# Sample-side retention inside the gate phase: where the decayed queries are read from, and the beats at which the sample and chunk steps are issued

A Trainium2 kernel in raw Bass, reviewed for correctness before it was run.

## The reference

~~~python
import math
import jax, jax.numpy as jnp
from jax import lax
import numpy as np
D_MODEL = 1024
BATCH = 1
SEQ = 1024
DEPTH = 1
DEC_BATCH = 8
DEC_SEQ = 8
PAST_LEN = 512
PAGE_SIZE = 128
DIFF_HEADS = 8
DIFF_HEAD_DIM = 64
DIFF_V_DIM = 2 * DIFF_HEAD_DIM
ROT_DIM = DIFF_HEAD_DIM // 4
ROPE_THETA = 500000.0
Q_BLOCK = 128
RET_HEADS = 4
RET_KEY_DIM = 256
RET_VALUE_DIM = 512
RET_THETA = 10000.0
RET_CHUNK = 128
FFN_HIDDEN = ((8 * D_MODEL // 3 + 255) // 256) * 256
NORM_EPS = 1e-5
NEG_INF = -1e30
DIFF_QK_W = DIFF_HEADS * 2 * DIFF_HEAD_DIM
DIFF_V_W = DIFF_HEADS * DIFF_V_DIM
RET_QK_W = RET_HEADS * RET_KEY_DIM
RET_V_W = RET_HEADS * RET_VALUE_DIM
IN_WIDTHS = (DIFF_QK_W, DIFF_QK_W, DIFF_V_W, RET_QK_W, RET_QK_W, RET_V_W, RET_V_W, D_MODEL, D_MODEL)
IN_W = sum(IN_WIDTHS)
kernel_name = "hybrid_diffattn_retention_decode_step"
F32 = jnp.float32
def rms_norm(x, g):
    xf = x.astype(F32)
    y = xf * lax.rsqrt(jnp.mean(xf * xf, axis=-1, keepdims=True) + NORM_EPS)
    return (y * g.astype(F32)).astype(x.dtype)
def rms_plain(xf):
    return xf * lax.rsqrt(jnp.mean(xf * xf, axis=-1, keepdims=True) + NORM_EPS)
def partial_rope(x, pos):
    half = ROT_DIM // 2
    freqs = jnp.exp(-math.log(ROPE_THETA) * jnp.arange(half, dtype=F32) * (2.0 / ROT_DIM))
    ang = pos[:, None] * freqs[None, :]
    cos = jnp.cos(ang)[None, :, None, None, :]
    sin = jnp.sin(ang)[None, :, None, None, :]
    xf = x.astype(F32)
    x1 = xf[..., :half]
    x2 = xf[..., half:ROT_DIM]
    out = jnp.concatenate([x1 * cos - x2 * sin, x2 * cos + x1 * sin, xf[..., ROT_DIM:]], axis=-1)
    return out.astype(x.dtype)
def ret_rotate(x, pos):
    half = RET_KEY_DIM // 2
    angle = jnp.exp(-math.log(RET_THETA) * jnp.linspace(0.0, 1.0, half, dtype=F32))
    ang = pos[:, None] * angle[None, :]
    cos = jnp.cos(ang)[None, :, None, :]
    sin = jnp.sin(ang)[None, :, None, :]
    xf = x.astype(F32).reshape(x.shape[:-1] + (half, 2))
    xe, xo = xf[..., 0], xf[..., 1]
    out = jnp.stack([xe * cos - xo * sin, xo * cos + xe * sin], axis=-1).reshape(x.shape)
    return out.astype(x.dtype)
def project_in(xn, w_in, pos):
    B, T = xn.shape[:2]
    splits = [int(s) for s in np.cumsum(IN_WIDTHS)[:-1]]
    qa, ka, va, qr, kr, vr, gr, gate_a, gate_b = jnp.split(xn @ w_in, splits, axis=-1)
    qa = partial_rope(qa.reshape(B, T, DIFF_HEADS, 2, DIFF_HEAD_DIM), pos)
    ka = partial_rope(ka.reshape(B, T, DIFF_HEADS, 2, DIFF_HEAD_DIM), pos)
    va = va.reshape(B, T, DIFF_HEADS, DIFF_V_DIM)
    qr = ret_rotate(qr.reshape(B, T, RET_HEADS, RET_KEY_DIM), pos)
    kr = ret_rotate(kr.reshape(B, T, RET_HEADS, RET_KEY_DIM), pos) * (RET_KEY_DIM ** -0.5)
    vr = vr.reshape(B, T, RET_HEADS, RET_VALUE_DIM)
    return qa, ka, va, qr, kr, vr, gr, gate_a, gate_b
def diff_scores(q, k, v, mask, lam):
    s = jnp.einsum('bqhcd,bkhcd->bhcqk', q, k).astype(F32) * (DIFF_HEAD_DIM ** -0.5)
    s = jnp.where(mask[None, None, None], s, NEG_INF)
    p = jax.nn.softmax(s, axis=-1)
    w = p[:, :, 0] - lam * p[:, :, 1]
    return jnp.einsum('bhqk,bkhe->bqhe', w.astype(v.dtype), v)
def diff_attn_prompt(q, k, v, lam):
    B, T = q.shape[:2]
    nb = T // Q_BLOCK
    qb = q.reshape(B, nb, Q_BLOCK, DIFF_HEADS, 2, DIFF_HEAD_DIM).swapaxes(0, 1)
    kpos = jnp.arange(T)
    def one_block(args):
        qi, bi = args
        qpos = bi * Q_BLOCK + jnp.arange(Q_BLOCK)
        return diff_scores(qi, k, v, qpos[:, None] >= kpos[None, :], lam)
    ob = lax.map(one_block, (qb, jnp.arange(nb)))
    return ob.swapaxes(0, 1).reshape(B, T, DIFF_HEADS, DIFF_V_DIM)
def diff_attn_sample(q, k_new, v_new, k_cache, v_cache, page_table, lam):
    DB, T = q.shape[:2]
    k_past = k_cache[page_table].reshape(DB, -1, DIFF_HEADS, 2, DIFF_HEAD_DIM)
    v_past = v_cache[page_table].reshape(DB, -1, DIFF_HEADS, DIFF_V_DIM)
    P = k_past.shape[1]
    k_all = jnp.concatenate([k_past, k_new], axis=1)
    v_all = jnp.concatenate([v_past, v_new], axis=1)
    mask = jnp.concatenate([jnp.ones((T, P), bool), jnp.tril(jnp.ones((T, T), bool))], axis=1)
    return diff_scores(q, k_all, v_all, mask, lam)
def ret_chunk(S, q, k, v, log_gamma):
    C = q.shape[1]
    idx = jnp.arange(C, dtype=F32)
    rel = idx[:, None] - idx[None, :]
    decay = jnp.where(rel >= 0, jnp.exp(log_gamma[:, None, None] * jnp.maximum(rel, 0.0)), 0.0)
    qk = jnp.einsum('bihd,bjhd->bhij', q, k) * decay[None]
    o = jnp.einsum('bhij,bjhe->bihe', qk, v)
    q_dec = jnp.exp((idx[:, None] + 1.0) * log_gamma[None, :])
    o = o + jnp.einsum('bihd,bhde->bihe', q * q_dec[None, :, :, None], S)
    k_dec = jnp.exp((C - 1.0 - idx)[:, None] * log_gamma[None, :])
    S_new = jnp.exp(C * log_gamma)[None, :, None, None] * S + jnp.einsum('bjhd,bjhe->bhde', k * k_dec[None, :, :, None], v)
    return S_new, o
def retention_prompt(q, k, v, log_gamma):
    B, T = q.shape[:2]
    nc = T // RET_CHUNK
    def chunks(x):
        return x.astype(F32).reshape((B, nc, RET_CHUNK) + x.shape[2:]).swapaxes(0, 1)
    S0 = jnp.zeros((B, RET_HEADS, RET_KEY_DIM, RET_VALUE_DIM), F32)
    S, o = lax.scan(lambda S, c: ret_chunk(S, c[0], c[1], c[2], log_gamma), S0, (chunks(q), chunks(k), chunks(v)))
    return S, o.swapaxes(0, 1).reshape(B, T, RET_HEADS, RET_VALUE_DIM)
def merge_out(oa, orr, gr, gate_a, gate_b, b_gate, subln_g, lam_init, w_pa, w_pb, w_o):
    B, T = oa.shape[:2]
    dtype = gr.dtype
    a = (rms_plain(oa.astype(F32)) * subln_g.astype(F32) * (1.0 - lam_init)).reshape(B, T, DIFF_V_W).astype(dtype)
    r = rms_plain(orr.astype(F32)).reshape(B, T, RET_V_W).astype(dtype) * jax.nn.silu(gr)
    ba, bb = jnp.split(b_gate, 2)
    m = jax.nn.sigmoid(gate_a + ba) * (a @ w_pa) + jax.nn.sigmoid(gate_b + bb) * (r @ w_pb)
    return m @ w_o
def swiglu(x, w_gu, w_down):
    g, u = jnp.split(x @ w_gu, 2, axis=-1)
    return (jax.nn.silu(g) * u) @ w_down
def setup_inputs(seed: int = 0) -> dict:
    key = jax.random.key(seed)
    ks = jax.random.split(key, 24)
    n_pages = PAST_LEN // PAGE_SIZE
    n_used = DEC_BATCH * n_pages
    n_phys = n_used + n_used // 4
    page_table = jax.random.permutation(ks[0], n_phys)[:n_used].reshape(DEC_BATCH, n_pages).astype(jnp.int32)
    def nrm(k, shape, scale):
        return scale * jax.random.normal(k, shape, F32)
    return {
        "x_prompt": nrm(ks[1], (BATCH, SEQ, D_MODEL), 1.0),
        "x_sample": nrm(ks[2], (DEC_BATCH, DEC_SEQ, D_MODEL), 1.0),
        "cache_k": nrm(ks[3], (DEPTH, n_phys, PAGE_SIZE, DIFF_HEADS, 2, DIFF_HEAD_DIM), 1.0),
        "cache_v": nrm(ks[4], (DEPTH, n_phys, PAGE_SIZE, DIFF_HEADS, DIFF_V_DIM), 1.0),
        "state_ret": nrm(ks[5], (DEPTH, DEC_BATCH, RET_HEADS, RET_KEY_DIM, RET_VALUE_DIM), 0.5),
        "page_table": page_table,
        "norm_mix_g": 1.0 + nrm(ks[6], (DEPTH, D_MODEL), 0.02),
        "w_in": nrm(ks[7], (DEPTH, D_MODEL, IN_W), D_MODEL ** -0.5),
        "b_gate": nrm(ks[8], (DEPTH, 2 * D_MODEL), 0.02),
        "lambda_q1": nrm(ks[9], (DEPTH, DIFF_HEAD_DIM), 0.1),
        "lambda_k1": nrm(ks[10], (DEPTH, DIFF_HEAD_DIM), 0.1),
        "lambda_q2": nrm(ks[11], (DEPTH, DIFF_HEAD_DIM), 0.1),
        "lambda_k2": nrm(ks[12], (DEPTH, DIFF_HEAD_DIM), 0.1),
        "subln_g": 1.0 + nrm(ks[13], (DEPTH, DIFF_V_DIM), 0.02),
        "w_pa": nrm(ks[14], (DEPTH, DIFF_V_W, D_MODEL), DIFF_V_W ** -0.5),
        "w_pb": nrm(ks[15], (DEPTH, RET_V_W, D_MODEL), RET_V_W ** -0.5),
        "w_o": nrm(ks[16], (DEPTH, D_MODEL, D_MODEL), D_MODEL ** -0.5),
        "norm_ffn_g": 1.0 + nrm(ks[17], (DEPTH, D_MODEL), 0.02),
        "w_gu": nrm(ks[18], (DEPTH, D_MODEL, 2 * FFN_HIDDEN), D_MODEL ** -0.5),
        "w_down": nrm(ks[19], (DEPTH, FFN_HIDDEN, D_MODEL), FFN_HIDDEN ** -0.5),
        "norm_final_g": 1.0 + nrm(ks[20], (D_MODEL,), 0.02),
    }
def reference(x_prompt, x_sample, cache_k, cache_v, state_ret, page_table,
              norm_mix_g, w_in, b_gate, lambda_q1, lambda_k1, lambda_q2, lambda_k2,
              subln_g, w_pa, w_pb, w_o, norm_ffn_g, w_gu, w_down, norm_final_g):
    T_p = x_prompt.shape[1]
    T_s = x_sample.shape[1]
    past = page_table.shape[1] * cache_k.shape[2]
    pos_p = jnp.arange(T_p, dtype=F32)
    pos_s = jnp.arange(T_s, dtype=F32) + past
    log_gamma = jnp.log(1.0 - jnp.exp2(-5.0 - jnp.arange(RET_HEADS, dtype=F32)))
    hp, hs = x_prompt, x_sample
    kp_l, vp_l, sp_l, ks_l, vs_l, ss_l = [], [], [], [], [], []
    for l in range(DEPTH):
        lam_init = 0.8 - 0.6 * math.exp(-0.3 * l)
        lam = (jnp.exp(jnp.sum(lambda_q1[l].astype(F32) * lambda_k1[l].astype(F32)))
               - jnp.exp(jnp.sum(lambda_q2[l].astype(F32) * lambda_k2[l].astype(F32))) + lam_init)
        xn = rms_norm(hp, norm_mix_g[l])
        qa, ka, va, qr, kr, vr, gr, g_a, g_b = project_in(xn, w_in[l], pos_p)
        oa = diff_attn_prompt(qa, ka, va, lam)
        s_p, orr = retention_prompt(qr, kr, vr, log_gamma)
        hp = hp + merge_out(oa, orr, gr, g_a, g_b, b_gate[l], subln_g[l], lam_init, w_pa[l], w_pb[l], w_o[l])
        hp = hp + swiglu(rms_norm(hp, norm_ffn_g[l]), w_gu[l], w_down[l])
        kp_l.append(ka)
        vp_l.append(va)
        sp_l.append(s_p.astype(x_prompt.dtype))
        xn = rms_norm(hs, norm_mix_g[l])
        qa, ka, va, qr, kr, vr, gr, g_a, g_b = project_in(xn, w_in[l], pos_s)
        oa = diff_attn_sample(qa, ka, va, cache_k[l], cache_v[l], page_table, lam)
        s_s, orr = ret_chunk(state_ret[l].astype(F32), qr.astype(F32), kr.astype(F32), vr.astype(F32), log_gamma)
        hs = hs + merge_out(oa, orr, gr, g_a, g_b, b_gate[l], subln_g[l], lam_init, w_pa[l], w_pb[l], w_o[l])
        hs = hs + swiglu(rms_norm(hs, norm_ffn_g[l]), w_gu[l], w_down[l])
        ks_l.append(ka)
        vs_l.append(va)
        ss_l.append(s_s.astype(state_ret.dtype))
    y_prompt = rms_norm(hp, norm_final_g)
    y_sample = rms_norm(hs, norm_final_g)
    return (y_prompt, y_sample, jnp.stack(kp_l), jnp.stack(vp_l), jnp.stack(sp_l),
            jnp.stack(ks_l), jnp.stack(vs_l), jnp.stack(ss_l))
_drawn_inputs = setup_inputs
def setup_inputs(seed=0):
    import zlib
    import numpy as np
    out = dict(_drawn_inputs(seed))
    spreads = {}
    factors = {'b_gate': 8.0,
     'lambda_q1': 8.0,
     'lambda_k1': 8.0,
     'subln_g': 6.538,
     'norm_ffn_g': 4.284,
     'norm_final_g': 2.957}
    for name, (base, spread) in spreads.items():
        noise = np.random.default_rng([zlib.crc32(name.encode()), seed]).standard_normal(out[name].shape)
        drawn = base * np.exp(spread * noise) if base else spread * noise
        out[name] = __import__('jax').numpy.asarray(drawn.astype(out[name].dtype))
    for name, factor in factors.items():
        out[name] = (out[name] * factor).astype(out[name].dtype)
    return out
~~~

## The kernel before

This version passed the check below.

Parts that the change does not touch are left out, as marked.

~~~python
import math
from contextlib import ExitStack
import numpy as np
import concourse.bass as bass
from concourse import mybir
F = mybir.dt.float32
R = mybir.dt.float32r
I32 = mybir.dt.int32
BF = mybir.dt.bfloat16
ALU = mybir.AluOpType
ACT = mybir.ActivationFunctionType
AX = mybir.AxisListType
D = 1024
TP = 1024
DB, DS = 8, 8
TS = DB * DS
T = TP + TS
NT = TP // 128 + 1
SAMPLE = NT - 1
KD = D // 128
PAST, PAGE = 512, 128
NPG = PAST // PAGE
N_PHYS = 40
DH, DHD, DV = 8, 64, 128
RH, RK, RV = 4, 256, 512
CH = 128
NC = TP // CH
FFN = 2816
NEG = -1e30
EPS = 1e-5
LAM_INIT = 0.8 - 0.6 * math.exp(-0.3 * 0)
WN = 512
N_TM = 14
N_FM = 8
N_GU = FFN // 256
DOWN_K = [8, 8, 6]
CHUNKS = [(0, 384), (384, 384), (768, 320)]
RING = 6
QA, KA, VA, QR, KR, VR = 0, 1024, 2048, 3072, 4096, 5120
PW = N_TM * WN
G_R, G_A, G_B = 0, 2048, 3072
W_TM, W_FM = 0, N_TM
W_PA = W_FM + N_FM
W_PB = W_PA + 2
W_O = W_PB + 4
W_GU = W_O + 2
W_DN = W_GU + N_GU
N_W = W_DN + 2 * len(DOWN_K)
W_NK = [KD] * W_DN + [k for k in DOWN_K for _ in range(2)]
PAIRS = FFN // 128
HT, HC = T // 2, T // 4
SLOTS = KD
FRONT = 3
OPERANDS = {True: ("A11", "A12", "A21", "A22"), False: ("A11", "S2", "A12", "S3", "S1", "A22", "S4")}
V_STEPS = {True: ("g", "h"), False: ("u2", "c11", "g", "u3", "c22", "u4", "c21", "h1", "c12", "g2", "h")}
S_STEPS = {True: ("sig",), False: ("p1", "sig", "sig2")}
V_LAST = ("g0", "h0", "g1", "h1", "g", "h")
S_LAST = ("sig0", "sig1", "sig")
# ... lines 59 to 74 left out
N_OPERANDS = operand(PAIRS)
DN_PART = [(0, 2), (2, 3), (3, NT)]
LAST_ORDER = [*range(NT - 4), SAMPLE, *range(NT - 4, NT - 1)]
def dn_place(w, t):
    return banks_before(w) + (LAST_ORDER.index(t) if w == N_W - 1 else t)
BY_DVE = [5, 6, 7]
PIECES = 2 * KD - len(BY_DVE) - 4
# ... lines 82 to 112 left out
def hybrid_layer(nc, x_prompt, x_sample, cache_k, cache_v, state_ret, page_table, norm_mix_g, w_in, b_gate,
# ... lines 114 to 118 left out
    sb = lambda name, shape, dt=F, st=ctx: st.enter_context(nc.sbuf_tensor(name, shape, dt))
    sem = lambda name: ctx.enter_context(nc.semaphore(name))
    proj = nc.dram_tensor("proj", [T, PW], F).ap()
    gates = nc.dram_tensor("gates", [4 * D, T], F).ap()
    a_t = nc.dram_tensor("a_t", [D, T], F).ap()
    r_t = nc.dram_tensor("r_t", [2 * D, T], F).ap()
    h_t = nc.dram_tensor("h_t", [FFN, T], F).ap()
# ... lines 126 to 172 left out
    psum = ctx.enter_context(nc.psum_tensor("psum", [128, 8, 512], F))
# ... lines 174 to 427 left out
    X_GROUPS = [1, 2, NT - 3]
# ... lines 429 to 482 left out
    VR_I = 5
    G_TM = 0
# ... lines 485 to 612 left out
    NQ = TP // 128
    STEPS = DH * NQ
# ... lines 615 to 618 left out
    HALF = TP // 2
    VR_UNITS = 4 * NT
    G_VR = 2 * NT * VR_I
    SB_, TB, XB, VB = 0, 4, 5, 6
# ... lines 623 to 663 left out
    X_AT = {}
# ... lines 665 to 671 left out
    X_LAST = ("O", 2 * DH - 1)
    X_ORDER = [("K", 0), ("Q", 0)] + [X_AT[n] for n in range(STEPS) if n in X_AT] + [X_LAST]
    X_LOADS = [x for x in X_ORDER if x[0] != "O"]
# ... lines 675 to 678 left out
    AHEAD, TAIL = 12, 6
    N_GROUPS = VR_UNITS * KD
# ... lines 681 to 692 left out
    UNITS_OF = {n: [u for u in range(VR_UNITS) if unit_beat(u) == n] for n in range(-1, STEPS + 1)}
# ... lines 694 to 1027 left out
    W_KR, W_VR = 6, 10
    G_KR = NT * W_KR
    DEC_AHEAD, DEC_BEAT = 8, 35
    assert DEC_AHEAD + DEC_BEAT * DB == VR_UNITS * KD
    ST, SN, PT_, BM, BQ = 0, 1, 2, 4, 5
    PAGES_OUT = NPG + 1
# ... lines 1034 to 1390 left out
    KT = RK // 128
    VT = RV // 128
    CHB = RH * NC
    BT, BO, BU, BR, BG, BN, BA = 0, 1, 2, 3, 4, 6, 7
    ROWS = 4 * N_FM
    LAG, BEAT = 4 * 24, 21
    G_FM = banks_before(W_FM)
# ... lines 1398 to 1419 left out
    nr_gate = gain[:, 512:768].rearrange("p (b n) -> p b n", b=VT)
    nqk_t = gain[:, 768:1024].rearrange("p (k n) -> p k n", n=TS)
    np_t = gain[0:TS, 768:896]
    n_qdec = gain[:, 1024:1088]
# ... lines 1424 to 1465 left out
    ns_stored = [sem(f"ns_stored{s}") for s in range(4)]
    nt_full = sem("nt_full")
    nt_read = sem("nt_read")
    nq_ready = sem("nq_ready")
    nqk_full = sem("nqk_full")
    np_ready = sem("np_ready")
# ... lines 1472 to 1481 left out
    def row_bank(c):
        return BN if c == CHB - 1 else BR
    def gate_holder(q):
        return max(v for v in range(3 * ROWS - 3) if gate_bank(v) == gate_bank(q))
    def chunk_kg(c):
        return LAG + BEAT * c
    QUAD_BANKS = (BO, BR, BN, BA)
    QUAD_AT = {}
# ... lines 1490 to 1493 left out
    STORE_AT = {at + 8 + 2 * j: (n // 2, j) for at, n in QUAD_AT.items() if n % 2 for j in range(4)}
    RELOAD_AT = {at + 9: (g + 1, j) for at, (g, j) in STORE_AT.items()}
    HIGH_AT = [3, 6, 15, 16, 18, 20, 22]
    LOW_AT = [5, 8, 17, 18, 20, 22, 23]
    LOAD_AT = {11: 3, 13: 4, 20: 5, 22: 6, 23: 7}
# ... lines 1499 to 1577 left out
                    if (row, x) == (0, 9):
                        load_own_keys(0)
                    if 24 * row + x in STORE_AT:
                        store_state(*STORE_AT[24 * row + x])
                    if 24 * row + x in RELOAD_AT:
                        load_state(*RELOAD_AT[24 * row + x])
                    if (r, x) == (3, 1) and g + 1 < 2 * RH:
                        load_own_keys(g + 1)
                        load_own_values(g + 1)
                    if row % 8 == 5 and x == 9:
                        sp.wait_ge(n_stored, 16 * i)
                        wait_gates(i)
                        sp.dma_start(nr_gate, sample_rows(gates, i)).then_inc(ng_loaded, 16)
                    if row % 8 == 7 and x == 3 and i + 1 < RH:
                        sp_load_qk_inputs(sp, i + 1)
                        sp_load_inputs(sp, i + 1)
                    if row % 8 == 7 and x == 9 and i + 1 < RH:
                        sp_load_own_rows(sp, i + 1)
                    if row % 8 == 7 and x == 11:
                        sp.wait_ge(n_ready, i + 1)
                        sp.dma_start(sample_rows(r_t, i), nr_gate).then_inc(n_stored, 16)
                    if (row, x) == (ROWS - 2, 23):
                        sp.wait_ge(s_a_stored, 16)
                        for j in range(3):
                            sp.wait_ge(ns_stored[j], 16 * 2 * RH)
                        sp_refill(sp, 0, 0)
                        sp_refill(sp, 0, 1)
                    if (row, x) == (ROWS - 1, 9):
                        sp.wait_ge(ns_stored[3], 16 * 2 * RH)
                        sp_refill(sp, 0, 2)
                    if row == ROWS - 1 and x in LOAD_AT:
                        sp_refill(sp, 0, LOAD_AT[x])
            yield 24 * ROWS + 5
            sp.wait_ge(upd_full, 2 * CHB)
            sp.dma_start(edge[:, SG:SG + T], gates[G_A:G_A + 128, :]).then_inc(sg_loaded, 16)
            store_gate(ROWS - 1)
        for s in range(2):
            sp.sem_inc(gate_stored[s], 16)
        sp.wait_ge(a_ready, 2 * DH)
        for j in range(4):
            load_state(0, j)
        load_decay(0)
        load_decay(1)
        load_chunk(0)
        load_first_values()
        load_own_values(0)
        for s in range(2):
            sp.wait_ge(a_stored[s], 16 * DH)
        beside = Beside(gate_steps())
        beside.to(LAG + 2)
        load_chunk(1)
        for c in range(CHB):
            at = chunk_kg(c)
            beside.to(at + 6)
            if c:
                store_rows(c - 1)
            beside.to(at + 12)
            load_gate(c)
            beside.to(at + 14)
            if c % NC == NC - 1:
                sp.wait_ge(state_ready, 2 * c + 2)
                sp.dma_start(ret_prompt[0, 0, c // NC, :, :].rearrange("(k p) e -> p k e", p=128), state).then_inc(
                    state_stored, 16)
            beside.to(at + 16)
            if c + 2 < CHB:
                load_chunk(c + 2)
            if c % NC == 2 and 2 <= c // NC + 1 < RH:
                load_decay(c // NC + 1)
        beside.to(math.inf)
        store_rows(CHB - 1)
        sp.wait_ge(rg_stored, 16 * CHB)
        sp.wait_ge(state_stored, 16 * RH)
        sp.wait_ge(n_stored, 16 * RH)
        for s in range(2):
            sp.wait_ge(gate_stored[s], 16 * (1 + ROWS // 2))
    def pe_gates(pe):
        issued = {"inner": 0, "rows": 0, "quads": 0}
        def sample_piece(row, x):
            g, r = divmod(row, 4)
            i, m = divmod(row, 8)
            if (m, x) == (0, 12):
                pe.wait_ge(n_loaded, 80 * (i + 1) if i else 32)
                pe.wait_ge(n_ready, i)
                for src, a in ((nq_in, 0), (nk_in, KT)):
                    for b in range(KT):
                        last = nc.tensor.transpose(psum[:, BN, (a + b) * TS:(a + b + 1) * TS],
                                                   src[:, b * 128:(b + 1) * 128], ident[0:TS, 0:TS])
                last.then_inc(nt_full, 1)
            if (m, x) == (0, 17):
                pe.wait_ge(nt_read, i + 1)
                for b in range(KT):
                    last = nc.tensor.matmul(psum[0:TS, BN, 0:TS], nqk_t[:, KT + b, :], nqk_t[:, b, :], start=b == 0,
                                            stop=b == KT - 1)
                last.then_inc(nqk_full, 1)
            if (r, x) == (1, 6):
                pe.wait_ge(ns_ready, 8 * g)
                if m == 1:
                    pe.wait_ge(np_ready, i + 1)
                    pe.wait_ge(nq_ready, i + 1)
                    nc.tensor.matmul(psum[:, BA, :], np_t, nv_in, start=True, stop=False)
                for j in range(4):
                    pe.wait_ge(ns_loaded[j], 16 * (g + 1))
                for b in range(KT):
                    for j in range(4):
                        last = nc.tensor.matmul(psum[32 * j:32 * j + 16, BA, :], q_own[:, b, g % 2 * 4 + j, :],
                                                n_state[j][:, b, :], start=m == 5 and b == 0, stop=b == KT - 1)
                last.then_inc(nr_full, 1)
            if 24 * row + x in QUAD_AT:
                quad = QUAD_AT[24 * row + x]
                of, b = divmod(quad, 2)
                if b == 0:
                    pe.wait_ge(own_ready, of + 2)
                    pe.wait_ge(own_v_loaded, 64 * (of + 1))
                    pe.wait_ge(nr_read, 3 * (of // 2) + (3 if of % 2 else 1))
                pe.wait_ge(rnorm_ready, issued["inner"])
                pe.wait_ge(r_ready, issued["rows"])
                pe.wait_ge(ns_ready, 4 * quad)
                for q, bank in enumerate(QUAD_BANKS):
                    nc.tensor.matmul(psum[:, bank, :], own_k[32 * q:32 * q + DS, b * 128:(b + 1) * 128],
                                     own_v[32 * q:32 * q + DS, :], start=True, stop=True,
                                     tile_position=(32 * q, 0)).then_inc(nu_full, 1)
                issued["quads"] += 1
            if (m, x) == (7, 4):
                pe.wait_ge(nn_ready, i + 1)
                pe.wait_ge(ns_ready, 2 * DB * (i + 1))
                for v in range(VT):
                    last = nc.tensor.transpose(psum[:, BN, v * 128:(v + 1) * 128], nr_rows[:, v * 128:(v + 1) * 128],
                                               ident[:, :])
                last.then_inc(nrr_full, 1)
        def last_row():
            row = ROWS - 1
            w, m, s = W_FM + row // 4, row % 4, row // 4 % 2
            for k in range(KD):
                for c, (a, width) in enumerate(CHUNKS):
                    q = 3 * row + c
                    if k == 0 and c == 1:
                        pe.wait_ge(ns_ready, 2 * DB * RH)
                    elif k == 0:
                        pe.wait_ge(bank_free, RING + G_FM + gate_holder(q) + 1)
                    sample_piece(row, 3 * k + c)
                    for n, (wt, x) in enumerate(((w_h, xt_h1), (w_h, xt_l1), (w_l, xt_h1))):
                        last = nc.tensor.matmul(psum[:, gate_bank(q), 0:width], wt[s][:, k, m * 128:(m + 1) * 128],
                                                x[:, k, a:a + width], start=k == 0 and n == 0, stop=k == KD - 1 and n == 2)
                    if k == KD - 1:
                        last.then_inc(bank_full, 1)
                    elif c == 2:
                        last.then_inc(xt_free, 1)
                    yield
        def gate_groups():
            for q in range(3 * ROWS - 3):
                row, c = divmod(q, 3)
                w, m, s, (a, width) = W_FM + row // 4, row % 4, row // 4 % 2, CHUNKS[c]
                if q == 0:
                    pe.wait_ge(out_read, STEPS)
                elif q == 1:
                    pe.wait_ge(x_read, len(X_ORDER) - 1)
                else:
                    pe.wait_ge(bank_free, RING + G_FM + q - 1)
                for k in range(KD):
                    sample_piece(row, 8 * c + k)
                    if m == 0 and c == 0 and k % 4 == 0:
                        pe.wait_ge(w_split, split_count(w, k // 4))
                    for n, (wt, x) in enumerate(((w_h, xt_h1), (w_h, xt_l1), (w_l, xt_h1))):
                        last = nc.tensor.matmul(psum[:, BG + q % 2, 0:width], wt[s][:, k, m * 128:(m + 1) * 128],
                                                x[:, k, a:a + width], start=k == 0 and n == 0, stop=k == KD - 1 and n == 2)
                    if k == KD - 1:
                        last.then_inc(bank_full, 1)
                    yield
            yield from last_row()
        groups = gate_groups()
        def gate(n):
            for _ in range(n):
                next(groups)
        def transposes(c):
            pe.wait_ge(rc_loaded, 32 * (c + 1))
            pe.wait_ge(pt_ready, c)
            for x, a in ((rq_in, 0), (rk_in, KT)):
                for k in range(KT):
                    last = nc.tensor.transpose(psum[:, BT, (a + k) * 128:(a + k + 1) * 128], x[:, k * 128:(k + 1) * 128],
                                               ident[:, :])
            last.then_inc(rt_full, 1)
        def products(c):
            pe.wait_ge(rt_read, c + 1)
            for k in range(KT):
                last = nc.tensor.matmul(psum[:, BT, 0:128], qk_t[:, KT + k, :], qk_t[:, k, :], start=k == 0,
                                        stop=k == KT - 1)
            last.then_inc(qk_full, 1)
# ... lines 1765 to 1821 left out
    def act_gates(act):
        def sample_piece(row, x):
            g, r = divmod(row, 4)
            i, m = divmod(row, 8)
            if (m, x) == (0, 14):
                act.wait_ge(nt_full, i + 1)
                act.wait_ge(nr_full, 2 * i)
                if i == 0:
                    act.wait_ge(a_stored[1], 16 * DH)
                nc.scalar.copy(nqk_t, psum[:, BN, 0:2 * KT * TS].rearrange("p (k n) -> p k n", n=TS)).then_inc(nt_read, 1)
            if (r, x) == (1, 2):
                act.wait_ge(own_k_loaded, 64 * (g + 1))
# ... lines 1834 to 1852 left out
                                     psum[:, gate_bank(q), 0:width], ACT.Sigmoid)
                nc.scalar.copy(edge[:, row % 2 * T + a:row % 2 * T + a + width],
                               psum[:, gate_bank(q), 0:width]).then_inc(sg_ready, 1)
                act.wait_ge(sg_ready, q + 1)
                act.sem_inc(bank_free, 1)
            else:
                if c == 0:
                    act.wait_ge(gate_stored[row % 2], 16 * (row // 2 + 1))
                    if row == 16:
                        act.wait_ge(gate_mul, 48)
                        act.wait_ge(const_loaded, 48)
                nc.scalar.activation(edge[:, row % 2 * T + a:row % 2 * T + a + width], psum[:, gate_bank(q), 0:width],
                                     ACT.Sigmoid, bias=bias[:, row - 16:row - 15]).then_inc(bank_free, 1)
                if c == 2:
                    act.wait_ge(bank_free, RING + G_FM + q + 1)
                    act.sem_inc(gate_ready, 1)
        def gate_steps():
            for row in range(ROWS):
                for x in range(24):
                    yield 24 * row + x
                    if x % 8 == 0 and (row or x) and (row < ROWS - 1 or x == 0):
                        unit(3 * row + x // 8 - 1)
                    sample_piece(row, x)
                    if row == ROWS - 1 and x in HIGH_AT:
                        act_refill(act, 0, HIGH_AT.index(x))
            yield 24 * ROWS
            for c in range(3):
                unit(3 * ROWS - 3 + c)
            act_refill(act, 0, KD - 1)
        beside = Beside(gate_steps())
        def chunk_t(c):
            act.wait_ge(rt_full, c + 1)
            act.wait_ge(ro_full, c)
            nc.scalar.copy(qk_t, psum[:, BT, :].rearrange("p (k n) -> p k n", n=128)).then_inc(rt_read, 1)
        def chunk_decay(c):
            i = c // NC
            act.wait_ge(rd_loaded[i % 2], 16 * (i // 2 + 1))
            act.wait_ge(rc_loaded, 32 * (c + 1))
            act.wait_ge(upd_full, 2 * c)
            nc.scalar.activation(k_dec_high, rk_in, ACT.Copy, scale=decay[i % 2][:, 129:130]).then_inc(kv_split, 1)
        def load_values(c):
            act.wait_ge(upd_full, 2 * c)
            i, n = divmod(c, NC)
            nc.scalar.dma_start(rv_in, proj[n * 128:(n + 1) * 128, i * RV + VR:(i + 1) * RV + VR]).then_inc(rv_loaded, 16)
        def values_high(c):
            act.wait_ge(rv_loaded, 16 * (c + 1))
            act.wait_ge(kv_split, 4 * c + 2)
            nc.scalar.copy(rv_high, rv_in).then_inc(kv_split, 1)
        beside.to(LAG - 7)
        chunk_t(0)
        chunk_decay(0)
        beside.to(LAG - 3)
        values_high(0)
        for c in range(CHB):
            at = chunk_kg(c)
            beside.to(at + 4)
            act.wait_ge(ro_full, c + 1)
            act.wait_ge(rr_full, c)
            act.wait_ge(rvar_ready, c - 1 if c else 0)
            nc.scalar.activation(r_rows, psum[:, BO, :], ACT.Square, scale=decay[c // NC % 2][:, 128:129],
                                 accum_out=r_sq[c % 2]).then_inc(rsq_ready, 1)
            if c + 1 < CHB:
                beside.to(at + 9)
                load_values(c + 1)
                chunk_decay(c + 1)
                beside.to(at + 11)
                chunk_t(c + 1)
                beside.to(at + 13)
                values_high(c + 1)
        beside.to(math.inf)
    def dve_root(dve, z, seed):
        v, y = root_v, root_y
        dstep.wait(dve)
        dstep.done(nc.vector.tensor_scalar(seed, v.bitcast(I32), 1, None, ALU.logical_shift_right))
        dstep.wait(dve)
        dstep.done(nc.vector.tensor_scalar(y.bitcast(I32), seed, -1.0, float(0x5f3759df), ALU.mult, ALU.add))
        dstep.wait(dve)
        for c in (-3.0, -12.0, -768.0):
            dstep.done(nc.vector.scalar_tensor_tensor(z, y, v, y, ALU.mult, ALU.mult))
            dstep.wait(dve)
            dstep.done(nc.vector.scalar_tensor_tensor(y, z, c, y, ALU.add, ALU.mult))
            dstep.wait(dve)
        dstep.done(nc.vector.tensor_scalar(y, y, -1.0 / 8192.0, None, ALU.mult))
        dstep.wait(dve)
    def dve_gates(dve):
        def sample_piece(row, x):
            g, r = divmod(row, 4)
            i, m = divmod(row, 8)
            if (m, x) == (0, 16):
                dve.wait_ge(nt_read, i + 1)
                dve.wait_ge(n_loaded, 80 * (i + 1))
                dve.wait_ge(nr_full, 2 * i)
                for b in range(KT):
                    for h in range(2):
                        last = nc.vector.tensor_tensor(
                            q_own[:, b, 4 * h:4 * h + 4, 8 * h:8 * h + 8],
                            nqk_t[:, b, 32 * h:32 * h + 32].rearrange("p (j t) -> p j t", t=DS),
                            n_qdec[:, 32 * h:32 * h + 32].rearrange("p (j t) -> p j t", t=DS), ALU.mult)
                last.then_inc(nq_ready, 1)
            if (m, x) == (0, 20):
                dve.wait_ge(nqk_full, i + 1)
                dve.wait_ge(nq_ready, i + 1)
                dstep.done(nc.vector.memset(np_t, 0.0))
                dstep.wait(dve)
                for h in range(2):
                    last = nc.vector.tensor_tensor(
                        np_t.rearrange("p (j r) -> p j r", r=32)[:, :, 8 * h:8 * h + 8],
                        psum[0:TS, BN, 32 * h:32 * h + 32].rearrange("p (j t) -> p j t", t=DS),
                        n_decay[:, 32 * h:32 * h + 32].rearrange("p (j t) -> p j t", t=DS), ALU.mult)
                last.then_inc(np_ready, 1)
            if 24 * row + x - 1 in QUAD_AT:
                quad = QUAD_AT[24 * row + x - 1]
                of, b = divmod(quad, 2)
                dve.wait_ge(rd_loaded[of // 2 % 2], 16 * (of // 4 + 1))
                dve.wait_ge(nr_full, of + 1)
                for q, bank in enumerate(QUAD_BANKS):
                    dve.wait_ge(nu_full, 4 * quad + q + 1)
                    s = n_state[q][:, b, :]
                    nc.vector.scalar_tensor_tensor(s, s, decay[of // 2 % 2][:, 131:132], psum[:, bank, :], ALU.mult,
                                                   ALU.add).then_inc(ns_ready, 1)
            if (m, x) == (5, 9):
                dve.wait_ge(nr_full, 2 * (i + 1))
                dve.wait_ge(nr_read, 3 * i + 1)
                nc.vector.tensor_tensor(nr_rows, nr_rows, psum[:, BA, :], ALU.add).then_inc(nr_read, 1)
            if (m, x) == (5, 15):
                dve.wait_ge(nr_read, 3 * i + 3)
                dstep.done(nc.vector.tensor_scalar(root_v, nr_var, 1.0 / RV, EPS, ALU.mult, ALU.add))
                dve_root(dve, root_z, root_seed)
                nc.vector.tensor_scalar(nr_rows, nr_rows, root_y, None, ALU.mult).then_inc(nn_ready, 1)
                dve.wait_ge(nn_ready, i + 1)
            if (m, x) == (7, 6):
                dve.wait_ge(nrr_full, i + 1)
                dve.wait_ge(ng_loaded, 16 * (i + 1))
                turned = psum[:, BN, :].rearrange("p (v j r) -> p v j r", v=VT, r=32)
                for h in range(2):
                    rows_h = nr_gate[:, :, 32 * h:32 * h + 32].rearrange("p v (j t) -> p v j t", t=DS)
                    last = nc.vector.tensor_tensor(rows_h, turned[:, :, :, 8 * h:8 * h + 8], rows_h, ALU.mult)
                last.then_inc(n_ready, 1)
        def unit(q):
            row, c = divmod(q, 3)
            a, width = CHUNKS[c]
            raw = edge[:, row % 2 * T + a:row % 2 * T + a + width]
            dve.wait_ge(sg_ready, q + 1)
            nc.vector.tensor_tensor(raw, raw, edge[:, SG0 + 384 * (q % 2):SG0 + 384 * (q % 2) + width],
                                    ALU.mult).then_inc(gate_mul, 1)
            if c == 2:
                dve.wait_ge(gate_mul, q + 1)
                dve.sem_inc(gate_ready, 1)
        def gate_steps():
            for row in range(ROWS):
                for x in range(24):
                    yield 24 * row + x
                    if x % 8 == 0 and 0 < 3 * row + x // 8 <= 48:
                        unit(3 * row + x // 8 - 1)
                    sample_piece(row, x)
                    if row == ROWS - 1 and x in LOW_AT:
                        dve_refill(dve, 0, LOW_AT.index(x))
        dve.wait_ge(a_ready, 2 * DH)
        dve.wait_ge(bank_full, G_FM)
        for s in range(2):
            dve.wait_ge(a_stored[s], 16 * DH)
        dstep.done(nc.vector.memset(q_own, 0.0))
        nc.vector.memset(own_k, 0.0).then_inc(own_ready, 1)
        dstep.wait(dve)
        beside = Beside(gate_steps())
        def between(c):
            i = c // NC
            dve.wait_ge(rd_loaded[i % 2], 16 * (i // 2 + 1))
            dve.wait_ge(qk_full, c + 1)
            dve.wait_ge(ro_full, c)
            dstep.done(nc.vector.tensor_tensor(p_t, psum[:, BT, 0:128], decay[i % 2][:, 0:128], ALU.mult))
            dstep.done(nc.vector.tensor_tensor(p_high, psum[:, BT, 0:128], decay[i % 2][:, 0:128], ALU.mult))
            dstep.wait(dve)
            nc.vector.tensor_tensor(p_low, p_t, p_high.bitcast(F), ALU.subtract).then_inc(pt_ready, 1)
        def keys_low(c):
            i = c // NC
            dve.wait_ge(kv_split, 4 * c + 1)
            nc.vector.scalar_tensor_tensor(k_dec_low, rk_in, decay[i % 2][:, 129:130], k_dec_high.bitcast(F), ALU.mult,
                                           ALU.subtract).then_inc(kv_split, 1)
        def values_low(c):
            dve.wait_ge(kv_split, 4 * c + 3)
            nc.vector.tensor_tensor(rv_low, rv_in, rv_high.bitcast(F), ALU.subtract).then_inc(kv_split, 1)
        def new_state(c, k):
            i, n = divmod(c, NC)
            dve.wait_ge(upd_full, 2 * c + k + 1)
            dve.wait_ge(ro_full, c + 1)
            if n == 0:
                dve.wait_ge(state_stored, 16 * i)
                last = nc.vector.tensor_copy(state[:, k, :], psum[:, BU, :])
            else:
                last = nc.vector.scalar_tensor_tensor(state[:, k, :], state[:, k, :], decay[i % 2][:, 130:131],
                                                      psum[:, BU, :], ALU.mult, ALU.add)
            last.then_inc(state_ready, 1)
        def gated(c):
            dve.wait_ge(rr_full, c + 1)
            dve.wait_ge(rg_loaded, 16 * (c + 1))
            slot = r_gate.rearrange("p b n -> p (b n)")
            nc.vector.tensor_tensor(slot, psum[:, row_bank(c), :], slot, ALU.mult).then_inc(r_ready, 1)
        def normalise(c):
            dve.wait_ge(rsq_ready, c + 1)
            dstep.done(nc.vector.tensor_scalar(root_v, r_sq[c % 2], 1.0 / RV, EPS, ALU.mult, ALU.add))
            z, seed = psum[:, BR, 0:1], psum[:, BR, 1:2]
            dve_root(dve, z, seed.bitcast(I32))
            dve.sem_inc(rvar_ready, 1)
            nc.vector.tensor_scalar(r_rows, psum[:, BO, :], decay[c // NC % 2][:, 128:129], root_y, ALU.mult,
                                    ALU.mult).then_inc(rnorm_ready, 1)
        beside.to(LAG - 5)
        keys_low(0)
        beside.to(LAG - 3)
        between(0)
        beside.to(LAG - 2)
        values_low(0)
        for c in range(CHB):
            at = chunk_kg(c)
            beside.to(at + 4)
            if c:
                gated(c - 1)
            new_state(c, 0)
            beside.to(at + 7)
            normalise(c)
            beside.to(at + 9)
            new_state(c, 1)
            if c + 1 < CHB:
                beside.to(at + 11)
                keys_low(c + 1)
                beside.to(at + 14)
                values_low(c + 1)
                beside.to(at + 16)
                between(c + 1)
        beside.to(math.inf)
        gated(CHB - 1)
        dve_refill(dve, 0, KD - 1)
    def xin(n, width):
        if n < NT:
            return gain[:, 0:width] if n % 2 == 0 else edge[:, T:T + width]
        return edge[:, 0:width] if n % 2 else edge[:, T:T + width]
    h_keep = nc.dram_tensor("h_keep", [T, D], F).ap()
    READ_BY = {"A11": "c11", "S2": "u2", "A12": "c11", "S3": "u3", "S1": "u4", "A22": "c21", "S4": "c12"}
    def fast_no(n, name):
        return 7 * (n - FRONT) + OPERANDS[False].index(name)
    s1_sum, s2_sum = (gain[:, 512 * i:512 * (i + 1)].rearrange("p (k n) -> p k n", n=128) for i in range(2))
    part_a, part_b = edge[:, 0:HT], edge[:, HT:T]
    def part_c(n):
        return edge[:, T * (1 + n % 2):T * (1 + n % 2) + HT]
    def part_d(n):
        return edge[:, T * (1 + n % 2) + HT:T * (2 + n % 2)]
    def halves(x):
        return x.rearrange("p (c n) -> p c n", c=2)
    def both(n, name):
        bank = 2 * (fast_no(n, name) % 4)
        return psum[:, bank:bank + 2, 0:HC]
    def op_h(o):
        return w_h[0][:, o % SLOTS, :].rearrange("p (k n) -> p k n", n=128)
    def op_l(o):
        return w_l[0][:, o % SLOTS, :].rearrange("p (k n) -> p k n", n=128)
    def op_source(n, name):
        if name in ("S1", "S2"):
            return s1_sum if name == "S1" else s2_sum
        up, h = {"A11": (0, 0), "A12": (0, 1), "A21": (1, 0), "A22": (1, 1), "S3": (1, 0), "S4": (0, 1)}[name]
        return stage[h][:, :, 256 * up + 128 * (n % 2):256 * up + 128 * (n % 2) + 128]
    def t_piece(t, k, low):
        i = 4 * (t - 1) + k
        if low:
            return tail_r[:, 2 * HT + HT * i:2 * HT + HT * (i + 1)]
        if i >= 14:
            return tail_r[:, HT * (i - 14):HT * (i - 13)]
        x = (w_h if i < 7 else w_l)[1][:, :, :].rearrange("p k n -> p (k n)")
        return x[:, HT * (i % 7):HT * (i % 7 + 1)]
    def t_sum(t, k):
        i = 4 * (t - 1) + k
        return tail_f[:, 2 * HT + HT * i:2 * HT + HT * (i + 1)]
    def x_piece(name, k, low):
        if name[0] == "T":
            return t_piece(int(name[1]), k, low)
        kb, half = k + 4 * (name[1] == "2"), name[2] == "2"
        return (xt_l2 if low else xt_h2)[:, kb, HT * half:HT * (half + 1)]
    T_SUM_AT = {(0, "g"): 0, (0, "h"): 1, (1, "g"): 2, (1, "h"): 3}
    T_LOW_AT = {(0, "h"): 0, (1, "g"): 1, (1, "h"): 2, (2, "g"): 3}
    def stage_loads(n):
        return W_GU * 32 + 64 * (n // 2 + 1)
    def op_after(q):
        o = q + SLOTS
        for n in range(PAIRS):
            if operand(n) <= o < operand(n + 1):
                return n, OPERANDS[plain(n)][o - operand(n)]
        return None
    m_source = [edge[:, 0:T], edge[:, T:2 * T], gain[:, :]]
    SG = 2 * T
    G_M, G_O, G_O1 = banks_before(W_PA), banks_before(W_O), banks_before(W_O) + NT
    G_GU, G_DN = banks_before(W_GU), banks_before(W_DN)
    N_MERGE = 3
    UNITS = D // 128
    O1_ORDER = []
    for t in range(NT + 2):
        O1_ORDER += [("O", t)] * (t < NT) + [("N", t - 2, b) for b in range(2) if t >= 2]
    def o1_place(*what):
        return G_O1 + O1_ORDER.index(what)
    xin_loaded = [sem(f"xin_loaded{s}") for s in range(3)]
    xh_ready = sem("xh_ready")
    xt_ready = sem("xt_ready")
    xt_free = sem("xt_free")
    sg_loaded = sem("sg_loaded")
    merged = sem("merged")
    s_done = sem("s_done")
    v_done = sem("v_done")
    sums_ready = sem("sums_ready")
    t_step = sem("t_step")
# ... lines 2160 to 2700 left out
def tables():
    f = np.float32
    pos = np.concatenate([np.arange(TP), np.tile(np.arange(DS) + PAST, DB)]).astype(f)
# ... lines 2704 to 2743 left out
_INS = ["x_prompt", "x_sample", "cache_k", "cache_v", "state_ret", "page_table", "norm_mix_g", "w_in", "b_gate",
        "lambda_q1", "lambda_k1", "lambda_q2", "lambda_k2", "subln_g", "w_pa", "w_pb", "w_o", "norm_ffn_g",
        "w_gu", "w_down", "norm_final_g"]
_OUTS = [(1, TP, D), (DB, DS, D), (1, 1, TP, DH, 2, DHD), (1, 1, TP, DH, DV), (1, 1, RH, RK, RV),
         (1, DB, DS, DH, 2, DHD), (1, DB, DS, DH, DV), (1, DB, RH, RK, RV)]
def kernel(**inputs):
# ... lines 2750 to 2753 left out
    for name, a in [*((n, inputs[n]) for n in _INS), *tables().items()]:
        a = np.ascontiguousarray(a)
        arrays[f"in_{name}_dram"] = a
        args.append(nc.dram_tensor(f"in_{name}_dram", a.shape, mybir.dt.from_np(a.dtype), kind="ExternalInput").ap())
    for i, shape in enumerate(_OUTS):
        args.append(nc.dram_tensor(f"out_{i}_dram", shape, F, kind="ExternalOutput").ap())
# ... lines 2760 to 2763 left out
~~~

## The change

The change removes stalls from the sample retention work woven between the gate matmuls. The Vector engine now builds `q_own` directly from the transposed queries in PSUM bank `BN`, so it no longer waits for the Scalar engine's copy into `nqk_t`. The query-key product moves to beat 20 and waits for both consumers of the transposes, and its decay step moves to beat 23. The sample root moves to beat 19 of row 5, and `normalise` is issued ahead of a gate unit that would fall on the same beat.

~~~diff
--- before.py
+++ after.py
@@ -1662,19 +1662,19 @@
                     for b in range(KT):
                         last = nc.tensor.transpose(psum[:, BN, (a + b) * TS:(a + b + 1) * TS],
                                                    src[:, b * 128:(b + 1) * 128], ident[0:TS, 0:TS])
                 last.then_inc(nt_full, 1)
-            if (m, x) == (0, 17):
+            if (m, x) == (0, 20):
                 pe.wait_ge(nt_read, i + 1)
+                pe.wait_ge(nq_ready, i + 1)
                 for b in range(KT):
                     last = nc.tensor.matmul(psum[0:TS, BN, 0:TS], nqk_t[:, KT + b, :], nqk_t[:, b, :], start=b == 0,
                                             stop=b == KT - 1)
                 last.then_inc(nqk_full, 1)
             if (r, x) == (1, 6):
                 pe.wait_ge(ns_ready, 8 * g)
                 if m == 1:
                     pe.wait_ge(np_ready, i + 1)
-                    pe.wait_ge(nq_ready, i + 1)
                     nc.tensor.matmul(psum[:, BA, :], np_t, nv_in, start=True, stop=False)
                 for j in range(4):
                     pe.wait_ge(ns_loaded[j], 16 * (g + 1))
                 for b in range(KT):
@@ -1937,22 +1937,21 @@
     def dve_gates(dve):
         def sample_piece(row, x):
             g, r = divmod(row, 4)
             i, m = divmod(row, 8)
-            if (m, x) == (0, 16):
-                dve.wait_ge(nt_read, i + 1)
+            if (m, x) == (0, 15):
+                dve.wait_ge(nt_full, i + 1)
                 dve.wait_ge(n_loaded, 80 * (i + 1))
                 dve.wait_ge(nr_full, 2 * i)
                 for b in range(KT):
                     for h in range(2):
                         last = nc.vector.tensor_tensor(
                             q_own[:, b, 4 * h:4 * h + 4, 8 * h:8 * h + 8],
-                            nqk_t[:, b, 32 * h:32 * h + 32].rearrange("p (j t) -> p j t", t=DS),
+                            psum[:, BN, b * TS + 32 * h:b * TS + 32 * h + 32].rearrange("p (j t) -> p j t", t=DS),
                             n_qdec[:, 32 * h:32 * h + 32].rearrange("p (j t) -> p j t", t=DS), ALU.mult)
                 last.then_inc(nq_ready, 1)
-            if (m, x) == (0, 20):
+            if (m, x) == (0, 23):
                 dve.wait_ge(nqk_full, i + 1)
-                dve.wait_ge(nq_ready, i + 1)
                 dstep.done(nc.vector.memset(np_t, 0.0))
                 dstep.wait(dve)
                 for h in range(2):
                     last = nc.vector.tensor_tensor(
@@ -1973,9 +1972,9 @@
             if (m, x) == (5, 9):
                 dve.wait_ge(nr_full, 2 * (i + 1))
                 dve.wait_ge(nr_read, 3 * i + 1)
                 nc.vector.tensor_tensor(nr_rows, nr_rows, psum[:, BA, :], ALU.add).then_inc(nr_read, 1)
-            if (m, x) == (5, 15):
+            if (m, x) == (5, 19):
                 dve.wait_ge(nr_read, 3 * i + 3)
                 dstep.done(nc.vector.tensor_scalar(root_v, nr_var, 1.0 / RV, EPS, ALU.mult, ALU.add))
                 dve_root(dve, root_z, root_seed)
                 nc.vector.tensor_scalar(nr_rows, nr_rows, root_y, None, ALU.mult).then_inc(nn_ready, 1)
@@ -2067,9 +2066,9 @@
             beside.to(at + 4)
             if c:
                 gated(c - 1)
             new_state(c, 0)
-            beside.to(at + 7)
+            beside.to(at + 6 if at % 8 == 2 else at + 7)
             normalise(c)
             beside.to(at + 9)
             new_state(c, 1)
             if c + 1 < CHB:
~~~

## The check

The check is the build for the chip, then a run in the instruction-level simulator with its race detector on. The run must end, and the outputs must be finite and agree with the reference within bounds. The ways it can end:

A. it passes
B. a data race: two accesses to the same memory (SBUF, PSUM or DRAM) that nothing orders, a PSUM bank conflict among them
C. a semaphore race: a wait that different increments can meet, or an increment or clear that is not ordered with a wait and can change what the wait sees
D. deadlock or hang: instructions wait on each other for ever, whether the build finds the cycle, the simulator stops, or the run times out
E. NaN or inf turns up in an output or on the way
F. wrong values: finite, but they differ from the reference by more than the check allows
G. a read of memory that was never written or still holds another tile's data, or an access out of bounds
H. the build refuses the kernel: no space, an operand or instruction that the hardware rules do not allow, or a check of the builder such as low-precision accumulation
I. the chip stops the program with an error

## The review, before the run

**Bank `BN`, in order of use**

- **First write.** The tensor engine writes four transposes at (0,12), after `pe.wait_ge(n_ready, i)`, and signals `nt_full`. Sample updates also use `BN` through `QUAD_BANKS`. They are drained before (7,4) by `pe.wait_ge(ns_ready, 2 * DB * (i + 1))`, so this write is safe.
- **Readers.** At (0,14) the Scalar engine waits `nt_full >= i+1` and copies `psum[:, BN, 0:2 * KT * TS]`, all 128 partitions and columns 0..255. At (0,15) the Vector engine now also waits `nt_full >= i+1`. It then issues four `tensor_tensor` reads of `psum[:, BN, b * TS + 32 * h ...]`, columns 0..127 on the same partitions.
- **Order between the readers.** The old line was `dve.wait_ge(nt_read, i + 1)`, and its source was `nqk_t` in SBUF. That wait is gone. The Vector engine's other waits, `n_loaded` and `nr_full >= 2*i`, do not involve this copy. The Scalar engine does not wait on `nq_ready`. Beats 14 and 15 are only places in two separate instruction streams, so one increment releases both readers.
- **Why two reads matter.** For bytes alone, two reads are harmless. For PSUM, the Trainium skill's page "PSUM — Partial Sum Buffer" says that two different engines on one bank and quadrant at the same time collide. It includes a Scalar read against a Vector read. The overlap occurs in all four trips, in all four quadrants. This place deserves the least trust.
- **Second write.** The product at (0,20) overwrites columns 0..63 after `nt_read` and the added `nq_ready`. Both readers are done, so this is safe.
- **Last read.** Beat 23 waits for `nqk_full`. The tensor engine's (1,6) matmul waits for `np_ready`, and the next group of sample updates comes after that. Safe.

**`nqk_t` and `np_t`**

They share `gain[0:64, 768:896]`. The memset waits for `nqk_full`, which follows the copy and the product's reads. The dropped `nq_ready` wait protected a Vector read of `nqk_t` that no longer exists. The next copy waits for `nr_full >= 2*i`. Safe.

**`q_own`**

The tensor engine reads it at (1,6). The `nq_ready` wait removed there is now made earlier in the same stream, at (0,20). Reuse is held by `nr_full >= 2*i`. Safe.

**Counts**

`nt_full`, `nt_read`, `nq_ready`, `nqk_full` and `np_ready` each rise once per `i`, against waits of `i+1`. `nr_full` rises twice per `i`.

**Deadlock**

- Beat 15 needs only the transposes of beat 12, the loads, and the previous trip. Beat 20 needs beats 14 and 15, and beat 23 needs beat 20.
- For `i=1` these are 207, 212 and 215, inside chunk 5 (`at`=201). The `q_own` step now precedes `normalise(5)` at 208, but its producer is at 204.
- For `i=2` and `i=3`, beats 15 and 16 fall in the same slot between Vector chunk steps. The later decay step can follow `between`, whose product does not need `np_ready`. No cycle is visible.

**`normalise`**

`at % 8 == 2` holds for chunks 2, 10, 18 and 26. `to(at + 6)` puts it before the step at 144, 312, 480 or 648. It needs `rsq_ready`, which comes from the Scalar step at `at + 4`. Safe.

**Root at (5,19)**

- For `i=2` (523) and `i=3` (715) it now follows `normalise(20)` and `normalise(29)`, where it used to precede them.
- The last instruction of `normalise` reads `root_y` without a later Vector wait. The new root first writes `root_v` and waits on `dstep`, twice, before rewriting `root_y`. In-order completion protects it, as the `last.then_inc` groups already assume.
- `nn_ready` still precedes (7,4).

**Shapes and numerics**

Query block `b` is transposed to column `b * TS`, so the new slice names the same values. Each multiply has one PSUM input and one SBUF input, which is allowed. No unwritten element is read.

**What stays open**

No line orders the two readers of `BN`. The remaining doubt is whether the detector counts a read against a read as a bank conflict.

Chances: A 35, B 56, C 1, D 4, E 0.5, F 1.5, G 0.5, H 1, I 0.5.

Forecast: B

## The result

The version failed with a data race.

~~~text
PsumBankConflict: PSUM bank conflict (core 0): DVE READ(psum) and the earlier Activation READ(psum) both use PSUM bank 6, partitions 0-31, and nothing orders them: the earlier instruction is Activation instruction #634 and engine DVE is only synchronized with Activation instructions through #633. Two engines may not access one 2048-byte PSUM bank within the same 32-partition quadrant at the same time, reads included and whether or not their bytes overlap (here partitions 0-127 on Activation and 0-127 on DVE): the bank is one single-ported RAM per partition and the hardware does not arbitrate. On trn2 the NEFF runs to completion and NRT reports TRAINIUM_NC_ERROR_TYPE_PSUM_COLLISION (NRT_EXEC_COMPLETED_WITH_ERR, code 1004), a colliding read can return corrupted data and a colliding Activation or DVE write is mostly dropped; measured for every pairing of a PE write, an Activation read or write and a DVE read or write in one block, clean across quadrants and across banks. Order the two with a semaphore wait, or put them on different banks. (neuron-cc's scheduler fences such pairs, in a pass concourse does not run; Tile serializes the accesses to each PSUM bank.)
Prior Instruction I-20779 : ACT TensorCopy wait:S[a_stored1]>=128 out=[dt.float32@gain_set+768:[[1088, 128], [1, 256]]] in=[dt.float32@psum_set+3072:[[4096, 128], [1, 256]]]  update:S[nt_read]++1
Current Instruction I-25289 : DVE TensorTensor wait:S[nr_full]>=0 out=[dt.float32@xs_flat_set+256:[[1024, 128], [16, 4], [1, 8]]] in=[dt.float32@psum_set+3072:[[4096, 128], [1, 32]], dt.float32@gain_set+1024:[[1088, 128], [1, 32]]] op=AluOpType.mult 
~~~

## The repair

A later version passed the same check. Against the failing version:

~~~diff
--- before.py
+++ after.py
@@ -1932,20 +1932,20 @@
             dstep.wait(dve)
             dstep.done(nc.vector.scalar_tensor_tensor(y, z, c, y, ALU.add, ALU.mult))
             dstep.wait(dve)
         dstep.done(nc.vector.tensor_scalar(y, y, -1.0 / 8192.0, None, ALU.mult))
         dstep.wait(dve)
     def dve_gates(dve):
         def sample_piece(row, x):
             g, r = divmod(row, 4)
             i, m = divmod(row, 8)
-            if (m, x) == (0, 15):
-                dve.wait_ge(nt_full, i + 1)
+            if (m, x) == (0, 16):
+                dve.wait_ge(nt_read, i + 1)
                 dve.wait_ge(n_loaded, 80 * (i + 1))
                 dve.wait_ge(nr_full, 2 * i)
                 for b in range(KT):
                     for h in range(2):
                         last = nc.vector.tensor_tensor(
                             q_own[:, b, 4 * h:4 * h + 4, 8 * h:8 * h + 8],
                             psum[:, BN, b * TS + 32 * h:b * TS + 32 * h + 32].rearrange("p (j t) -> p j t", t=DS),
                             n_qdec[:, 32 * h:32 * h + 32].rearrange("p (j t) -> p j t", t=DS), ALU.mult)
                 last.then_inc(nq_ready, 1)
~~~

## Why

**The fault.** Two engines read PSUM bank `BN` after the same event, and nothing orders one against the other.

In `pe_gates`, piece (0,12) writes the transposes into `psum[:, BN, ...]` and signals with `last.then_inc(nt_full, 1)`. In `act_gates`, piece (0,14) waits `act.wait_ge(nt_full, i + 1)`, copies `psum[:, BN, 0:2 * KT * TS]` into `nqk_t`, and signals `nt_read`.

Before the change, the Vector step waited `dve.wait_ge(nt_read, i + 1)` and read `nqk_t` in SBUF. That one wait kept the Vector engine behind the copy.

The change altered both halves of the step. Its source became `psum[:, BN, b * TS + 32 * h:b * TS + 32 * h + 32]`, and its wait became `dve.wait_ge(nt_full, i + 1)`. Its other waits, on `n_loaded` and `nr_full`, say nothing about the copy.

**How the message comes about.**

- The Activation instruction carries `wait:S[a_stored1]>=128`. In this piece only `if i == 0:` emits that wait, and 16 * 8 = 128. It updates `nt_read` and reads 256 columns, which is 2 * 2 * 64.
- The DVE instruction carries `S[nr_full]>=0`, which is `2 * i` with `i` = 0. The pair therefore belongs to trip 0.
- Both PSUM inputs start at `psum_set+3072`, which is 6 * 512, so both are in bank 6 at column 0. The DVE one is the `b` = 0, `h` = 0 multiply.
- The copy is Activation instruction #634, and DVE is "only synchronized with Activation instructions through #633". The increment of `nt_read` that would have told DVE about #634 is the one it stopped waiting for.

Beats 14 and 15 order nothing by themselves. They are positions in two separate instruction streams.

**The repair.** The line that cures the fault is `dve.wait_ge(nt_read, i + 1)` in place of the `nt_full` wait. The copy itself increments `nt_read`, so the multiplies start only when the copy has finished reading the bank. This is a true order, not a way round the checker. `nt_full` is still covered, because the copy waited for it.

The move from beat 15 to beat 16 changes where the step is issued. It does not create the order. Whether the restored wait would also pass at beat 15 is not run.

The source stays in PSUM. The order against the product that overwrites `BN` therefore still rests on `pe.wait_ge(nq_ready, i + 1)` at (0,20), which this change added and the repair keeps.

**Lines with no part in it.** The decay step at (0,23), the root at (5,19) and `beside.to(at + 6 if at % 8 == 2 else at + 7)` are untouched by the repair, and the repaired version passed with them.

**What is not settled.** The run stopped at trip 0. The same waits leave trips 1 to 3 unordered by reading, but no run shows a report there. With `nt_read` restored, the Vector step waits for the Scalar copy again, so that part of the aim is given up. No timing is shown for either version.

## On a chip

It could do harm on a chip: the Trainium skill's "PSUM — Partial Sum Buffer" page lists a ScalarE read with a VectorE read on one bank and quadrant among the measured collisions, with error 1004 and mostly wrong data for colliding readers. Whether these two reads would overlap in time in this kernel is not shown; the code only leaves them free to.

## The review in hindsight

The review was right. The deciding step was to set the removed wait beside the new source: "The old line was `dve.wait_ge(nt_read, i + 1)`, and its source was `nqk_t` in SBUF. That wait is gone." It then checked that the remaining Vector waits "do not involve this copy", and that beats in two streams give no order. The tool reported exactly this pair of reads.

There are two real flaws. The review says "The overlap occurs in all four trips". The code shows only that order is missing in all four. On trip 0 the copy also waits for `a_stored[1]` and the multiplies wait for `n_loaded`, so an overlap in time is possible but not established.

The review also ended on "whether the detector counts a read against a read as a bank conflict" and left A at 35. It had already cited the page that includes a Scalar read against a Vector read, and ending B names a PSUM bank conflict. The page speaks of the chip and not of the detector, so some doubt was fair, but the two together supported a smaller one.

## What to carry to other kernels

When a consumer's source moves from an SBUF copy to the PSUM bank behind that copy, list every other engine that touches the bank, readers included. Two engines released by one producer's semaphore are not ordered against each other by that semaphore, and on a PSUM bank and quadrant even two reads need an order. Before a wait is replaced by an earlier one, write down every instruction the old wait kept apart, not only the data it delivered.
